# A change to a kernel

A Trainium2 kernel in raw Bass. Each change is traced through the code before it is run; then its result is given, and at the end why.

## The inputs

From the reference program:

~~~python
D_MODEL = 1024
BATCH = 1
SEQ = 512
DEPTH = 2
DEC_BATCH = 1
DEC_SEQ = 64
PAST_LEN = 256
CHUNK = 64
N_META = 16
Q_BLOCK = 128
N_A_LAYERS = DEPTH // 2
N_B_LAYERS = DEPTH - N_A_LAYERS
FOX_HEAD_DIM = 64
FOX_HEADS = D_MODEL // FOX_HEAD_DIM
FOX_WIDTH = FOX_HEADS * FOX_HEAD_DIM
MLA_HEADS = 16
MLA_NOPE = 64
MLA_ROPE = 32
MLA_V = 64
KV_RANK = D_MODEL // 4
Q_RANK = 3 * D_MODEL // 8
D_FF = 4 * D_MODEL
ROPE_BASE = 10000.0
RMS_EPS = 1e-6
NEG = -1e30
FOX_SCALE = FOX_HEAD_DIM ** -0.5
MLA_SCALE = (MLA_NOPE + MLA_ROPE) ** -0.5
kernel_name = 'yoco_fox_mla_streaming_encoder_step'
_drawn_inputs = setup_inputs
def setup_inputs(seed: int = 0) -> dict:
    key = jax.random.key(seed)
    ks = jax.random.split(key, 32)
    f32 = jnp.float32
    def nrm(k, shape, scale=1.0):
        return jax.random.normal(k, shape, f32) * scale
    return {
        'x_prompt': nrm(ks[0], (BATCH, SEQ, D_MODEL)),
        'x_sample': nrm(ks[1], (DEC_BATCH, DEC_SEQ, D_MODEL)),
        'cache_fox_k': nrm(ks[2], (N_A_LAYERS, DEC_BATCH, PAST_LEN, FOX_HEADS, FOX_HEAD_DIM)),
        'cache_fox_v': nrm(ks[3], (N_A_LAYERS, DEC_BATCH, PAST_LEN, FOX_HEADS, FOX_HEAD_DIM)),
        'cache_fox_logf': jax.nn.log_sigmoid(4.5 + nrm(ks[4], (N_A_LAYERS, DEC_BATCH, PAST_LEN, FOX_HEADS), 1.5)),
        'cache_mla_ckv': nrm(ks[5], (DEC_BATCH, PAST_LEN, KV_RANK)),
        'cache_mla_krope': nrm(ks[6], (DEC_BATCH, PAST_LEN, MLA_ROPE)),
        'meta_tokens': nrm(ks[7], (N_META, D_MODEL)),
        'norm_mix': 1.0 + nrm(ks[8], (DEPTH, D_MODEL), 0.02),
        'norm_ffn': 1.0 + nrm(ks[9], (DEPTH, D_MODEL), 0.02),
        'w_in_a': nrm(ks[10], (N_A_LAYERS, D_MODEL, 3 * FOX_WIDTH + FOX_HEADS), D_MODEL ** -0.5),
        'b_f': 3.0 + 3.0 * jax.random.uniform(ks[11], (N_A_LAYERS, FOX_HEADS), f32),
        'w_o_a': nrm(ks[12], (N_A_LAYERS, FOX_WIDTH, D_MODEL), FOX_WIDTH ** -0.5),
        'kv_norm': 1.0 + nrm(ks[13], (D_MODEL,), 0.02),
        'w_kv_down': nrm(ks[14], (D_MODEL, KV_RANK + MLA_ROPE), D_MODEL ** -0.5),
        'ckv_norm': 1.0 + nrm(ks[15], (KV_RANK,), 0.02),
        'w_kv_up': nrm(ks[16], (KV_RANK, MLA_HEADS * (MLA_NOPE + MLA_V)), KV_RANK ** -0.5),
        'w_q_down': nrm(ks[17], (N_B_LAYERS, D_MODEL, Q_RANK), D_MODEL ** -0.5),
        'q_norm': 1.0 + nrm(ks[18], (N_B_LAYERS, Q_RANK), 0.02),
        'w_q_up': nrm(ks[19], (N_B_LAYERS, Q_RANK, MLA_HEADS * (MLA_NOPE + MLA_ROPE)), Q_RANK ** -0.5),
        'w_o_b': nrm(ks[20], (N_B_LAYERS, MLA_HEADS * MLA_V, D_MODEL), (MLA_HEADS * MLA_V) ** -0.5),
        'w_up': nrm(ks[21], (DEPTH, D_MODEL, D_FF), D_MODEL ** -0.5),
        'w_down': nrm(ks[22], (DEPTH, D_FF, D_MODEL), D_FF ** -0.5),
        'final_norm': 1.0 + nrm(ks[23], (D_MODEL,), 0.02),
    }
def setup_inputs(seed=0):
    import zlib
    import numpy as np
    out = dict(_drawn_inputs(seed))
    spreads = {}
    factors = {'norm_mix': 2.867,
     'kv_norm': 2.77,
     'ckv_norm': 3.042,
     'q_norm': 8.0,
     'final_norm': 8.418,
     'cache_mla_ckv': 2.791,
     'cache_mla_krope': 4.05}
    for name, (base, spread) in spreads.items():
        noise = np.random.default_rng([zlib.crc32(name.encode()), seed]).standard_normal(out[name].shape)
        drawn = base * np.exp(spread * noise) if base else spread * noise
        out[name] = __import__('jax').numpy.asarray(drawn.astype(out[name].dtype))
    for name, factor in factors.items():
        out[name] = (out[name] * factor).astype(out[name].dtype)
    return out
~~~

## The kernel

This version passes the check below. Parts that the changes do not touch are left out, as marked.

~~~python
from contextlib import ExitStack
import concourse.bass as bass
from concourse import mybir
F32 = mybir.dt.float32
F32R = mybir.dt.float32r
ALU = mybir.AluOpType
ACT = mybir.ActivationFunctionType
AX = mybir.AxisListType
P = 128
D = 1024
KD = D // P
SEQ, SAM, META, PAST = 512, 64, 16, 256
T = SEQ + SAM + META
TX = SAM + META
# ... lines 15 to 17 left out
KEYS = T + PAST
HEADS, HD = 16, 64
PAIRS = HEADS // 2
ROPE = 32
# ... lines 22 to 29 left out
R_FOX, R_MLA = HD + 4, HD + ROPE
HEAD_ROWS = 2 * HD + 4
GROUPS = (6, 9)
TILE_ROWS = [P] * NT + [TX]
W_IN0 = 0
KVD0, QD0, KVU0, QU0, W_END = 12, 14, 16, 18, 22
# ... lines 36 to 45 left out
def build(nc, io):
    ctx = ExitStack()
    with ctx:
# ... lines 49 to 55 left out
        def at(name, shape, dt, offset):
            return nc.alloc_sbuf_tensor_at(name, shape, dt, offset=(offset + 31) // 32 * 32)
# ... lines 58 to 63 left out
        R_W = region(8 * HALF * 4)
        R_G = region(2 * KD * T * 4)
        R_O = region(2 * KD * T * 4)
# ... lines 67 to 70 left out
        R_WT = R_W + 4 * HALF * 4
        prob = [at(f"prob{c}", [P, P_N], F32, o) for c, o in enumerate((R_W, R_WT))]
        kh = [at(f"kh{c}", [P, KEYS], F32R, R_W + 8192 + 4096 * c) for c in range(2)]
        kl = [at(f"kl{c}", [R_MLA, KEYS], F32R, R_WT + 8192 + 4096 * c) for c in range(2)]
        pth = at("pth", [P, 2800], F32R, R_W + 16384)
# ... lines 76 to 81 stand in the diff
        natk = [None, [at(f"natk1_{i}", [P, 7, 4 * HD], F32, R_G + 9216 + 7168 * i) for i in range(2)]]
        natv_first = [at(f"natv_first{i}", [P, 7, P], F32, R_O + 28672 + 3584 * i) for i in range(2)]
        natv0 = [at(f"natv0_{i}", [P, 7, P], F32, R_G + 12736 + 3584 * i) for i in range(2)]
        vh = at("vh", [P, 2, 7, P], F32R, R_G + 23552)
        vl = at("vl", [P, 2, 7, P], F32R, R_G + 23552 + 7168)
        yT = at("yT", [P, KD, T1], F32, R_G)
        oh = at("oh", [P, PAIRS, T], F32R, R_O)
        ol = at("ol", [P, PAIRS, T], F32R, R_O + KD * T * 4)
# ... lines 90 to 95 left out
        AT = at("AT", [P, KEYS], F32R, R_O + 28672)
# ... lines 97 to 105 left out
        bh = at("bh", [P, 4, 4, TH], F32R, R_G)
        bl = at("bl", [P, 4, 4, TH], F32R, R_G + KD * T * 4)
# ... lines 108 to 114 left out
        ckvTh = at("ckvTh", [P, 2, KEYS], F32R, R_O)
# ... lines 116 to 154 left out
        krn = at("krn", [P, 7, ROPE], F32, R_G + 20000)
        zr = at("zr", [P, 5, ROPE], F32, keys)
        krt = at("krt", [P, 4, 5, ROPE // 2], F32, R_G + 21056)
# ... lines 158 to 162 left out
        kv_mla = nc.dram_tensor("kv_mla", (KEYS, HEADS * 2 * HD), F32, kind="Internal").ap()
        qT = nc.dram_tensor("q_turned", (HEADS * HEAD_ROWS, T), F32, kind="Internal").ap()
        kT = nc.dram_tensor("k_turned", (HEADS * HEAD_ROWS, KEYS), F32, kind="Internal").ap()
        qT3 = qT.rearrange("(h r) n -> h r n", r=HEAD_ROWS)
        kT3 = kT.rearrange("(h r) n -> h r n", r=HEAD_ROWS)
        ps = ctx.enter_context(nc.psum_tensor("ps", [P, 8, 512], F32))
        pf = ps[:, :, :].rearrange("p b c -> p (b c)")
        def sem(name):
            return ctx.enter_context(nc.semaphore(name))
# ... lines 172 to 177 left out
        hi_done, lo_done, half_used = sem("hi_done"), sem("lo_done"), sem("half_used")
# ... lines 179 to 184 left out
        wf_hi, wf_lo, f_ps, f_chain, f_exp, F_ps, F_ready = (sem(n) for n in (
            "wf_hi", "wf_lo", "f_ps", "f_chain", "f_exp", "F_ps", "F_ready"))
        blk_ps, blk_evac = sem("blk_ps"), sem("blk_evac")
        kt_ps, kt_hi, kt_lo, aug_ps, aug_ready, aug_out = (sem(n) for n in (
# ... lines 189 to 195 stand in the diff
        v_hi, v_split = sem("v_hi"), sem("v_split")
        s_ps, max_done, exp_done, recip_done, p_ready = (sem(n) for n in (
            "s_ps", "max_done", "exp_done", "recip_done", "p_ready"))
        g_ps, g_hi, g_lo = sem("g_ps"), sem("g_hi"), sem("g_lo")
        av_done, o_hi, o_lo, p_zero = sem("av_done"), sem("o_hi"), sem("o_lo"), sem("p_zero")
        wo_in, wo_hi, wo_lo, wo_ps = (sem(n) for n in ("wo_in", "wo_hi", "wo_lo", "wo_ps"))
# ... lines 202 to 216 left out
        def piece_shape(j):
            if j < KVD0:
                return 4, 512
            if KVD0 <= j < QD0:
# ... lines 221 to 226 left out
        def piece_gain(j, k):
            if j < KVD0:
# ... lines 229 to 284 left out
        def wait_tile(eng, b, t):
            if t < NT:
                eng.wait_ge(blk_ps, 4 * b + t + 1)
            else:
                eng.wait_ge(half_used, 2 * b + 2)
        def wait_lat(eng, n):
            if n < 28:
                eng.wait_ge(half_used, KVU0 + 1 + n // 14) if n % 14 == 13 else eng.wait_ge(lat_ps, n - n // 14 + 1)
            else:
                m = n - 28
                eng.wait_ge(half_used, QU0 + 1 + m // 5) if m % 5 == 4 else eng.wait_ge(lat_ps, 26 + m - m // 5 + 1)
# ... lines 296 to 351 left out
        S_BANK = [0, 1, 2, 0, 2]
        Z_BANK = [6, 7, 4]
        def logits(u):
            rows, n, b = TILE_ROWS[u], unit_keys(u)[1], S_BANK[u]
            if u == NT - 1:
                return ps[0:rows, b:b + 2, 0:n // 2], lambda row: row.rearrange("p (a c) -> p a c", a=2)
            return ps[0:rows, b, 0:n], lambda row: row
        P_PARTS = [(0, 0), (1, 0), (2, 0), (3, 0), (3, 1), (NT, 0)]
        def place(layer, h, what, k):
            if layer == 0 or (isinstance(h, int) and (h < 1 or h >= HEADS - 1)):
                return k
            return [0, 2, 4, 6, 7, 8][k] if what == "p" else 2 * k + 1
        def group_at(layer, h, q):
            if layer == 0:
                return h * 6 + (q - 6)
            if isinstance(h, int):
# ... lines 368 to 371 left out
        def qk_split(h):
            return group_at(1, h - 1, place(1, h - 1, "q", 2)) + 1 if isinstance(h, int) else h * 9 - 6
        def prep_group(q, slot):
            rq, rk = R_MLA, HD
            def copies(bank, q_, k_, pt):
                if q == 0:
                    return [(q_[slot][0:rq, 0:SEQ], ps[0:rq, bank, 0:SEQ])]
                if q == 1:
                    return [(k_[slot][0:rk, 0:336], ps[0:rk, bank, 0:336]),
                            (q_[slot][0:rq, SEQ:T], ps[0:rq, bank, 336:416])]
                return [(k_[slot][0:rk, 336:KEYS], ps[0:rk, bank, 0:SEQ])]
# ... lines 383 to 387 left out
            return pf[:, c:c + D].rearrange("p (k c) -> p k c", c=P)[:, :, 0:TILE_ROWS[t]]
        def two_banks(pair, n):
            return ps[:, 2 * pair:2 * pair + 2, 0:n // 2]
        def halves(ap):
# ... lines 392 to 397 stand in the diff
            return pf[:, 1024 * (t % 4):1024 * (t % 4) + D]
        block = ctx.enter_context(nc.Block())
        @block.sync
        def _(sp):
# ... lines 402 to 427 left out
            def load_wo(layer):
                sp.wait_ge(lo_done, KVD0 if layer == 0 else W_END)
                for m in range(KD):
                    sp.dma_start(wo_raw(m), wo_src(layer, m)).then_inc(wo_in, 16)
            def store_turned(g, hf, t):
# ... lines 433 to 435 left out
                for low in range(2):
                    for p in range(2):
                        dst = kT3[8 * hf + p:8 * hf + 8:2, HD * low:HD * low + HD, c:c + r].rearrange("a r n -> r a n")
                        src = kst[HD * p:HD * p + HD, g % 3, low, :].rearrange("r (a n) -> r a n", n=P)[:, :, 0:r]
                        sp.dma_start(dst, src.bitcast(F32)).then_inc(kt_out[g % 3], 16)
            for b, (kind, hf) in enumerate(BLOCKS):
# ... lines 442 to 449 left out
                for t in range(5):
# ... lines 451 to 453 left out
                    cols = slice(512 * hf, 512 * hf + 512)
                    src = stg[:, n % 4, :]
                    op, os_ = (ovp, ovs) if kind == "v" else (okp, oks)
                    if t < NT:
                        sp.dma_start(op[META + P * t:META + P * t + P, cols], src).then_inc(done, 16)
                    else:
                        sp.dma_start(os_[:, cols], src[0:SAM]).then_inc(done, 16)
                        sp.dma_start(op[0:META, cols], src[SAM:TX]).then_inc(done, 16)
                    for g, f, tt in turns(b, t):
                        store_turned(g, f, tt)
                    if b == 2 and t == 2:
                        sp.wait_ge(aug_ready, 1)
                        k_aug, q_aug = (AT[64 * i:64 * i + 64, :].bitcast(F32) for i in range(2))
                        for v in range(4):
                            sp.dma_start(kT3[:, 2 * HD + v, :], k_aug[16 * v:16 * v + 16, :]).then_inc(aug_out, 16)
                            sp.dma_start(qT3[:, 2 * HD + v, 0:SEQ], q_aug[16 * v:16 * v + 16, 336:KEYS]).then_inc(aug_out, 16)
# ... lines 470 to 482 stand in the diff
                sp.dma_start(nv[:, 5:7, :], io["cache_v"][:, c].rearrange("(t p) n -> p t n", p=P)).then_inc(nat_v[i], 16)
            for g, f, tt in turns(len(BLOCKS), 0):
                store_turned(g, f, tt)
            for j in range(PAIRS):
                sp.wait_ge(qt_lo, j + 1)
                for p in range(2):
                    for low in range(2):
                        sp.dma_start(qT3[2 * j + p, HD * (1 - low):HD * (1 - low) + HD, :],
                                     qst[HD * p:HD * p + HD, j % 3, low, :].bitcast(F32)).then_inc(qt_out[j % 3], 16)
                if j == 3:
                    for i in range(3):
                        sp.wait_ge(kt_out[i], 64 * len(range(i, 14, 3)))
# ... lines 495 to 502 stand in the diff
                    fox_v(0, 0, natv_first[0])
                    fox_v(1, 1, natv_first[1])
                if j == 5:
# ... lines 506 to 522 stand in the diff
                sp.dma_start(nk[:, 0:NT, :], kv_mla[0:SEQ, c].rearrange("(t p) n -> p t n", p=P)).then_inc(nat_qk[slot], 16)
                sp.dma_start(nk[0:TX, NT, :], kv_mla[SEQ:T, c]).then_inc(nat_qk[slot], 16)
                sp.dma_start(nk[:, 5:7, :], kv_mla[T:, c].rearrange("(t p) n -> p t n", p=P)).then_inc(nat_qk[slot], 16)
            def mla_q(j, slot):
                c = bass.ds(j * (2 * R_MLA), 2 * R_MLA)
                nq = natq[1][slot]
                sp.dma_start(nq[:, 0:NT, :], q_mla[0:SEQ, c].rearrange("(t p) n -> p t n", p=P)).then_inc(nat_qk[slot], 16)
                sp.dma_start(nq[0:TX, NT, :], q_mla[SEQ:T, c]).then_inc(nat_qk[slot], 16)
            def mlp_loads(layer):
# ... lines 532 to 547 left out
                with sp.Fori(0, NCH // 2 - 1) as i:
# ... lines 549 to 552 left out
                    sp.nop()
# ... lines 554 to 567 left out
            sp.wait_ge(half_used, KVU0)
# ... lines 569 to 582 left out
            for n in range(28):
                t, blk = (n % 14) // 2, 2 * (n // 14) + n % 2
                rows = P if t != NT else TX
                r0 = P * t if t <= NT else T + P * (t - 5)
                sp.wait_ge(lat_evac, n + 1)
                sp.dma_start(kv_mla[r0:r0 + rows, 512 * blk:512 * blk + 512],
                             stn[0:rows, n % 4, :]).then_inc(st_out[n % 4], 16)
# ... lines 590 to 605 left out
            with sp.Fori(0, PAIRS // 2 - 1) as i:
                for k in range(2):
                    sp.wait_ge(g_ps, i * 36 + (18 * k + 6 + 6 * HEADS))
                    mla_q(2 * i + (k + 2), k)
                    sp.wait_ge(v_split, i * 2 + (k + 1 + PAIRS))
# ... lines 611 to 623 left out
        def _(pool):
# ... lines 625 to 639 left out
            def normalise(layer, h, c, u):
                n = unit_keys(u)[1]
                rows = P if u < NT else TX
                off = P_OFF[u] + (64 if u < NT else 0)
                pool.wait_ge(recip_done, h * 5 + (5 * HEADS * layer + u + 1))
                g.tensor_tensor(prob[c][0:rows, off:off + n], prob[c][0:rows, off:off + n],
                                rs[0:rows, u:u + 1].to_broadcast([rows, n]), ALU.mult).then_inc(p_ready, 1)
# ... lines 647 to 653 stand in the diff
                        pool.wait_ge(nat_qk[slot], turn * 80 + 80)
                    if after_av:
                        pool.wait_ge(av_done, j * 2 + (HEADS * layer - 2))
# ... lines 657 to 663 stand in the diff
                if part == 0:
                    src, r, t = views[0]
                    g.tensor_tensor(vh[r, slot, NT, :].rearrange("p (h d) -> p h d", h=2), src.rearrange("p t h d -> p (t h) d"),
                                    ones[r, :].rearrange("p (h d) -> p h d", h=2), ALU.mult).then_inc(v_hi, 1)
                    for src, r, t in views[1:]:
                        g.tensor_copy(vh[r, slot, t, :].rearrange("p t (h d) -> p t h d", h=2), src).then_inc(v_hi, 1)
                    pool.wait_ge(v_hi, j * 3 + 3 + 3 * PAIRS * layer)
                    return
                for src, r, t in (views[0:1] + views[2:3] if part == 1 else views[1:2]):
                    i = g.tensor_tensor(vl[r, slot, t, :].rearrange("p t (h d) -> p t h d", h=2), src,
                                        vh[r, slot, t, :].bitcast(F32).rearrange("p t (h d) -> p t h d", h=2), ALU.subtract)
                if part == 2:
                    i.then_inc(v_split, 1)
            def attention(layer):
                def head(h, c):
                    for u in range(5):
                        normalise(layer, h, c, u)
                def head_and_v(h, c, j, slot, turn):
                    for u in range(3):
                        normalise(layer, h, c, u)
                        split_v(layer, j, slot, turn, u, True)
                    normalise(layer, h, c, 3)
                    normalise(layer, h, c, 4)
                for j in range(2):
                    if layer == 0:
# ... lines 689 to 695 stand in the diff
                    head(4 * i + 5, 1)
                    head_and_v(4 * i + 6, 0, 2 * i + 3, 1, i + 1)
                    head(4 * i + 7, 1)
            def weight_sum(layer, c, par, what, first=False):
# ... lines 700 to 747 left out
        def _(act):
            s = nc.scalar
            def hi(j):
                act.wait_ge(raw_in[j % 4], 16 * (j // 4 + 1))
                if j >= 4:
                    act.wait_ge(half_used, j - 3)
# ... lines 754 to 765 left out
            def wo_high(layer, m):
                act.wait_ge(wo_in, 128 * (layer + 1))
                if m == 0:
                    act.wait_ge(s_ps, 5 * (HEADS * layer + HEADS - 1))
                elif m == 1:
                    act.wait_ge(s_ps, 5 * HEADS * (layer + 1))
# ... lines 772 to 819 left out
            for b, (kind, hf) in enumerate(BLOCKS):
                for t in range(5):
# ... lines 822 to 832 left out
                    if b == 2 and t == 1:
                        act.wait_ge(aug_ps, 1)
                        s.activation(AT[:, 0:336], ps[:, 4, 0:336], ACT.Copy)
                        s.activation(AT[:, 336:KEYS], ps[:, 5, :], ACT.Copy).then_inc(aug_ready, 1)
# ... lines 837 to 855 left out
            def attention(layer):
                U0, G0, H0 = 5 * HEADS * layer, GROUPS[0] * HEADS * layer, HEADS * layer
                def exp(h, c, u):
                    n = unit_keys(u)[1]
                    rows = P if u < NT else TX
                    off = P_OFF[u] + (64 if u < NT else 0)
                    act.wait_ge(max_done, h * 5 + (U0 + u + 1))
                    src, form = logits(u)
                    s.activation(form(prob[c][0:rows, off:off + n]), src, ACT.Exp,
                                 bias=nmx[0:rows, u:u + 1], accum_out=sm[0:rows, u:u + 1]).then_inc(exp_done, 1)
                def group(h, q, what):
# ... lines 867 to 870 left out
                    dst, src = copies[-1]
                    s.activation(dst, src, ACT.Copy).then_inc(g_hi, 1)
# ... lines 873 to 876 left out
                def out(head, p, pair):
                    act.wait_ge(av_done, head + (H0 + 1))
                    s.activation(oh[64 * p:64 * p + 64, pair, :], pf[0:HD, 3072:3072 + T],
                                 ACT.Copy).then_inc(o_hi, 1)
                def fox_step(h, c, pair, first=False, last=False):
                    for u in range(2):
                        if not first:
                            turned(h, u)
                        elif u == 0:
                            act.wait_ge(half_used, KVD0 - 1)
# ... lines 887 to 921 left out
                step = mla_step if layer else fox_step
# ... lines 923 to 926 left out
                if layer == 0:
                    for i in range(3):
                        act.wait_ge(qt_out[i], 64 * len(range(i, PAIRS, 3)))
# ... lines 930 to 964 left out
            def operands(layer, gain):
# ... lines 966 to 970 left out
                def step(m, units):
                    k = m % 4
                    if m + 2 < KD:
                        wo_high(layer, m + 2)
                    act.wait_ge(x_ready, KD * (b - 1) + m + 1)
                    if m < 4:
                        s.activation(operand("B11", k, False, h), xT[:, m, first], ACT.Copy, scale=gain_of(m)).then_inc(op_hi, 1)
                        s.activation(pre[k][:, 1, 0:h], xT[:, m, second], ACT.Copy,
                                     scale=gN[:, gain + m:gain + m + 1]).then_inc(op_hi, 1)
                        square(b, m)
                        act.wait_ge(op_tmp, N_TMP * layer + TMP_COUNT["T1", k])
                        s.activation(operand("T1", k, False, h), pre[k][:, 0, 0:h], ACT.Copy).then_inc(op_hi, 1)
                    else:
                        s.activation(operand_pair("B21", k, False, h), halves(xT[:, m, 0:2 * h]), ACT.Copy,
                                     scale=gain_of(m)).then_inc(op_hi, 1)
                        act.wait_ge(op_tmp, N_TMP * layer + TMP_COUNT["T2", k])
                        s.activation(operand_pair("T2", k, False, h), t23[:, :, 0:h], ACT.Copy).then_inc(op_hi, 1)
                        square(b, m)
                    for u in units:
                        up_hi(layer, 0, 0, u, True)
                    if m >= 4:
                        act.wait_ge(op_tmp, N_TMP * layer + TMP_COUNT["T4", k])
                        s.activation(operand("T4", k, False, h), pre[k][:, 0, 0:h], ACT.Copy).then_inc(op_hi, 1)
# ... lines 994 to 1062 left out
            for f in range(2):
                act.wait_ge(zT_ps, f + 1)
                s.activation(ckvTh[:, f, :], pf[:, 1024 * f:1024 * f + KEYS], ACT.Copy).then_inc(zT_hi, 1)
# ... lines 1066 to 1111 left out
        def _(dve):
# ... lines 1113 to 1247 left out
            def query_lo(j):
                if j % 4 == 3:
                    dve.wait_ge(half_used, 10 + 2 * (j // 4))
# ... lines 1251 to 1258 left out
            def attention(layer):
                U0, G0, H0 = 5 * HEADS * layer, GROUPS[0] * HEADS * layer, HEADS * layer
                def row_max(h, u):
                    n = unit_keys(u)[1]
                    rows = P if u < NT else TX
                    dve.wait_ge(s_ps, h * 5 + (U0 + u + 1))
                    v.tensor_reduce(nmx[0:rows, u:u + 1], logits(u)[0], AX.XY if u == NT - 1 else AX.X, ALU.max,
                                    negate=True).then_inc(max_done, 1)
                def recip(h, u):
                    rows = P if u < NT else TX
                    dve.wait_ge(exp_done, h * 5 + (U0 + u + 1))
                    v.reciprocal(rs[0:rows, u:u + 1], sm[0:rows, u:u + 1]).then_inc(recip_done, 1)
                def group(h, q, what):
# ... lines 1272 to 1277 left out
                    v.tensor_tensor(dst, src, hi_part.bitcast(F32), ALU.subtract).then_inc(g_lo, 1)
# ... lines 1279 to 1282 left out
                def out(head, p, pair):
                    rows = slice(64 * p, 64 * p + 64)
                    dve.wait_ge(o_hi, head + (H0 + 1))
# ... lines 1286 to 1354 left out
                def clear_prob():
                    dve.wait_ge(half_used, KVD0 - 1 if layer == 0 else W_END)
# ... lines 1357 to 1370 left out
                step = mla_step if layer else fox_step
# ... lines 1372 to 1404 left out
            def operands(layer, gain):
# ... lines 1406 to 1414 left out
                def step(m, units):
                    k = m % 4
                    dve.wait_ge(wo_ps, KD * layer + m + 1)
                    a = halves(xT[:, m, 0:n])
                    v.tensor_tensor(a, a, two_banks(m % 2, n), ALU.add).then_inc(x_ready, 1)
                    dve.wait_ge(x_ready, KD * (b - 1) + m + 1)
                    def weights():
                        if m + 2 < KD:
                            wo_low(layer, m + 2)
                        for u in units:
                            up_lo(layer, 0, 0, u, True)
                    if m < 4:
                        hi_ready("B12", k)
                        v.scalar_tensor_tensor(pre[k][:, 0, 0:h], xT[:, m, first], gain_of(m), pre[k][:, 1, 0:h],
                                               ALU.mult, ALU.add).then_inc(op_tmp, 1)
                        v.scalar_tensor_tensor(operand("B11", k, True, h), xT[:, m, first], gain_of(m),
                                               operand("B11", k, False, h).bitcast(F32), ALU.mult, ALU.subtract).then_inc(op_lo, 1)
                        weights()
                        hi_ready("T1", k)
                        tmp_ready("T1", k)
                        v.tensor_tensor(operand("T1", k, True, h), pre[k][:, 0, 0:h],
                                        operand("T1", k, False, h).bitcast(F32), ALU.subtract).then_inc(op_lo, 1)
                    else:
                        x22 = xT[:, m, second].unsqueeze(1).to_broadcast([P, 2, h])
                        if k:
                            dve.wait_ge(op_lo, N_LO * layer + LO_COUNT["T4", k - 1])
                        v.scalar_tensor_tensor(t23[:, :, 0:h], x22, gain_of(m), pre[k][:, :, 0:h],
                                               ALU.mult, ALU.add).then_inc(op_tmp, 1)
                        hi_ready("B21", k)
                        v.scalar_tensor_tensor(operand_pair("B21", k, True, h), halves(xT[:, m, 0:2 * h]), gain_of(m),
                                               operand_pair("B21", k, False, h).bitcast(F32), ALU.mult, ALU.subtract).then_inc(op_lo, 1)
                        tmp_ready("T2", k)
                        hi_ready("T2", k)
                        v.tensor_tensor(operand_pair("T2", k, True, h), t23[:, :, 0:h],
                                        operand_pair("T2", k, False, h).bitcast(F32), ALU.subtract).then_inc(op_lo, 1)
                        v.scalar_tensor_tensor(pre[k][:, 0, 0:h], xT[:, m, first], gain_of(m), t23[:, 0, 0:h],
                                               ALU.mult, ALU.subtract).then_inc(op_tmp, 1)
                        weights()
                        hi_ready("T4", k)
                        tmp_ready("T4", k)
                        v.tensor_tensor(operand("T4", k, True, h), pre[k][:, 0, 0:h],
                                        operand("T4", k, False, h).bitcast(F32), ALU.subtract).then_inc(op_lo, 1)
# ... lines 1457 to 1559 left out
            for zi in range(10):
# ... lines 1561 to 1565 left out
                else:
                    dve.wait_ge(half_used, QD0 if zi < 5 else KVU0)
# ... lines 1568 to 1639 left out
        def _(pe):
# ... lines 1641 to 1685 left out
            def turn_keys(g, hf, t):
# ... lines 1687 to 1693 left out
                for a in range(4):
                    src = stg[0:r, (5 * (2 + hf) + t) % 4, P * a:P * a + P] if t <= NT else \
# ... lines 1696 to 1698 left out
            for b in range(len(BLOCKS)):
                for t in range(5):
# ... lines 1701 to 1716 left out
                    i.then_inc(blk_ps if t < NT else half_used, 1)
# ... lines 1718 to 1769 left out
            def query_block(j):
# ... lines 1771 to 1775 left out
                for k in range(KD):
# ... lines 1777 to 1781 left out
                    c = slice(P * (j % 4), P * (j % 4) + P)
# ... lines 1783 to 1787 left out
                    if j % 4 == 3 and k == 3:
                        i.then_inc(half_used, 1)
                i.then_inc(half_used if j % 4 == 3 else q_ps, 1)
            for j in range(PAIRS - 1):
                query_block(j)
            def attention(layer):
                U0, G0, H0 = 5 * HEADS * layer, GROUPS[0] * HEADS * layer, HEADS * layer
                R = R_FOX if layer == 0 else R_MLA
                m0 = MD * layer
                def scores(h, c, u):
                    k0, n = unit_keys(u)
                    rows = P if u < NT else TX
                    q0 = P * u
                    before = [-1, -1, 0, 2, 3][u] + U0
# ... lines 1802 to 1808 stand in the diff
                    mk0 = n - P if u < NT else 0
                    mcol = m0 if u < NT else m0 + P
                    parts = 2 if u == NT - 1 else 1
                    for part in range(parts):
                        bank = S_BANK[u] + part
                        c0, c1 = n // parts * part, n // parts * (part + 1)
                        out = ps[0:rows, bank, 0:c1 - c0]
                        kk = slice(k0 + c0, k0 + c1)
                        mm(out, passes[0][0], passes[0][1][:, kk], True, False)
                        if c1 > mk0:
                            te.matmul(ps[0:rows, bank, max(mk0 - c0, 0):c1 - c0], idr[:, 0:rows],
                                      mask[:, mcol + max(c0 - mk0, 0):mcol + c1 - mk0], start=False, stop=False,
                                      skip_group_check=True)
                        for a, b in passes[1:]:
                            i = mm(out, a, b[:, kk], False, b is passes[-1][1] and a is passes[-1][0])
                    i.then_inc(s_ps, 1)
                def free_bank(h, q):
                    if not (isinstance(h, int) and group_at(layer, h, q) + G0 < 3):
# ... lines 1827 to 1845 left out
                def prep(h, g, nxt_c, nat):
# ... lines 1847 to 1856 left out
                    elif g == 1:
# ... lines 1858 to 1860 left out
                        i = te.transpose(ps[0:R, bank, 336:416], nq[0:TX, NT, qc:qc + R], ident[0:TX, 0:TX])
# ... lines 1862 to 1865 left out
                def weighted_v(head, part, groups, pair, vs, p):
                    d = slice(HD * p, HD * p + HD)
                    pe.wait_ge(g_lo, groups)
                    if part == 0:
                        pe.wait_ge(v_split, pair + (PAIRS * layer + 1))
                        if not (isinstance(head, int) and head + H0 < 1):
                            pe.wait_ge(o_lo, head + H0)
                    if part < 3:
                        ptv_h = pth[:, 0:2560].rearrange("p (b q) -> p b q", q=512)
                        ptv_l = ptl[:, 0:2560].rearrange("p (b q) -> p b q", q=512)
                        for b in ((0, 2, 1), (0, 2), (3, 4, 1))[part]:
                            t, rows = (NT, TX) if b == 0 else (b - 1, P)
                            first_q = 0 if part == 0 else 256
                            q0, q1 = max(first_q, P * max(b - 1, 0)), first_q + 256
                            out = pf[0:HD, 3072 + q0:3072 + q1]
                            pr_h, pr_l = ptv_h[0:rows, b, q0:q1], ptv_l[0:rows, b, q0:q1]
                            te.matmul(out, vh[0:rows, vs, t, d], pr_h, start=(b == 0), stop=False, skip_group_check=True)
                            te.matmul(out, vh[0:rows, vs, t, d], pr_l, start=False, stop=False, skip_group_check=True)
                            te.matmul(out, vl[0:rows, vs, t, d], pr_h, start=False, stop=(b == 1), skip_group_check=True)
                        return
                    for b, (t, rows) in enumerate(((5, P), (6, P), (NT, TX))):
                        out = ps[0:HD, 7, 0:TX]
                        c0 = 2560 + TX * b
                        te.matmul(out, vh[0:rows, vs, t, d], pth[0:rows, c0:c0 + TX], start=(b == 0), stop=False)
                        te.matmul(out, vh[0:rows, vs, t, d], ptl[0:rows, c0:c0 + TX], start=False, stop=False)
                        i = te.matmul(out, vl[0:rows, vs, t, d], pth[0:rows, c0:c0 + TX], start=False, stop=(b == 2))
                    i.then_inc(av_done, 1)
                def rest(h, part, pair, vs, p):
                    groups = p_split(layer, h - 1, 4 if part < 3 else 5) + G0
# ... lines 1895 to 1901 stand in the diff
                        scores(h, c, 3)
                        scores(h, c, 4)
# ... lines 1904 to 1910 stand in the diff
                    scores(h, c, 2)
                    if second:
                        rest(h, 1, pair - 1, 1 - nat, c)
                        rest(h, 2, pair - 1, 1 - nat, c)
                    p_turn(h, c, 2)
                    if second:
                        rest(h, 3, pair - 1, 1 - nat, c)
# ... lines 1918 to 1922 left out
                    weighted_v(h - 1, 0, p_split(layer, h, 1) + G0, pair if c else pair - 1, nat if c else 1 - nat, 1 - c)
                def mla_step(h, c, pair, nat, turn=0, first=False, last=False):
                    second = not (isinstance(h, int) and h < 2)
                    for u in range(5):
# ... lines 1927 to 1937 left out
                        if second and u < 2:
                            for part in ((1, 2), (3,))[u]:
                                rest(h, part, pair - 1, 1 - nat, c)
                        if u == 4 and not first:
                            p_turn(h, c, 5)
                            weighted_v(h - 1, 0, p_split(layer, h, 1) + G0, pair if c else pair - 1, nat if c else 1 - nat, 1 - c)
                step = mla_step if layer else fox_step
# ... lines 1945 to 1949 left out
                pe.wait_ge(masks_ready, 2)
                if layer == 1:
                    pe.wait_ge(nat_qk[0], 80)
                    for g in range(3):
# ... lines 1954 to 1964 stand in the diff
                    if k0 == 0:
                        pe.wait_ge(wo_lo, KD * layer + 1)
                        pe.wait_ge(exp_done, U0 + 5 * HEADS - 1)
                        pe.wait_ge(o_lo, H0 + HEADS - 2)
                    n = T if layer == 0 else T1
                    return transposed(0, wo_half(wuh, 0), wo_half(wul, 0), slice(0, P), oh, ol, KD, n, k0, k1)
                for k in range(6):
                    p_turn(HEADS, 0, k)
                    if k < 3:
                        rest(HEADS, k + 1, PAIRS - 1, 1, 0)
                    if k == 4:
                        wo_first(0, 2)
                        weighted_v(HEADS - 1, 0, p_split(layer, HEADS, 1) + G0, PAIRS - 1, 1, 1)
                wo_first(2, PAIRS - 1)
                for part in (1, 2, 3):
                    weighted_v(HEADS - 1, part, p_split(layer, HEADS, 4 if part < 3 else 5) + G0, PAIRS - 1, 1, 1)
                pe.wait_ge(o_lo, H0 + HEADS)
                wo_first(PAIRS - 1, PAIRS).then_inc(wo_ps, 1)
            def out_projection(layer):
# ... lines 1984 to 1986 left out
                for m in range(1, KD):
# ... lines 1988 to 1990 left out
                    i = transposed(m % 2, wo_half(wuh, m), wo_half(wul, m), slice(0, P), oh, ol, KD, n)
                    i.then_inc(wo_ps, 1)
            def transposed(pair, w_h, w_l, c, x_h, x_l, k_n, n, k0=0, k1=None):
                for k in range(k0, k_n if k1 is None else k1):
                    for p, (w, x) in enumerate(((w_h, x_h), (w_h, x_l), (w_l, x_h))):
                        for t in range(2):
                            i = te.matmul(ps[:, 2 * pair + t, 0:n // 2], w[:, k, c], x[:, k, t * (n // 2):(t + 1) * (n // 2)],
# ... lines 1998 to 2065 left out
            for zi in range(10):
# ... lines 2067 to 2080 left out
                i.then_inc(z_ps if t < NT else half_used, 1)
# ... lines 2082 to 2091 left out
            for n in range(28):
# ... lines 2093 to 2103 left out
                i.then_inc(half_used if n % 14 == 13 else lat_ps, 1)
# ... lines 2105 to 2115 left out
            for n in range(20):
# ... lines 2117 to 2124 left out
                i.then_inc(half_used if t == NT else lat_ps, 1)
# ... lines 2126 to 2171 left out
    for layer in range(2):
# ... lines 2173 to 2216 left out
~~~

## The check

Each version is built for the chip and then run in the instruction-level simulator with its race detector on. The run must end, and the outputs must be finite and agree with the reference within bounds. A version can fail by a data race, a semaphore race, a deadlock, NaN or inf, wrong values, a read of memory that it has not written, or a refusal by the build. The simulator fills memory that was never written with NaN and refuses most reads of bytes that still belong to an earlier tile.

## Change 1, to the kernel above

~~~diff
--- before.py
+++ after.py
@@ -76,6 +76,10 @@
         ptl = at("ptl", [P, 2800], F32R, R_WT + 16384)
         qh = [at(f"qh{c}", [P, T], F32R, R_W + 27584 + 2368 * c) for c in range(2)]
         ql = [at(f"ql{c}", [R_MLA, T], F32R, R_WT + 27584 + 2368 * c) for c in range(2)]
+        kh.append(at("kh2", [P, KEYS], F32R, R_G))
+        kl.append(at("kl2", [P, KEYS], F32R, R_G + 3392))
+        qh.append(at("qh2", [P, T], F32R, R_G + 6784))
+        ql.append(at("ql2", [P, T], F32R, R_G + 9152))
         xgh = at("xgh", [P, KD, T], F32R, R_G)
         xgl = at("xgl", [P, KD, T], F32R, R_G + KD * T * 4)
         natq = [None, [at(f"natq1_{i}", [P, 5, 2 * R_MLA], F32, R_G + 3840 * i) for i in range(2)]]
@@ -189,7 +193,7 @@
             "kt_ps", "kt_hi", "kt_lo", "aug_ps", "aug_ready", "aug_out"))
         kt_out, qt_out = [sem(f"kt_out{i}") for i in range(3)], [sem(f"qt_out{i}") for i in range(3)]
         q_ps, q_tmp, qt_hi, qt_lo, rq_ps, rq_ready = (sem(n) for n in ("q_ps", "q_tmp", "qt_hi", "qt_lo", "rq_ps", "rq_ready"))
-        kq_in = [sem("kq_in0"), sem("kq_in1")]
+        kq_in = [sem(f"kq_in{i}") for i in range(3)]
         st_out = [sem(f"st_out{i}") for i in range(4)]
         lg_out = sem("lg_out")
         nat_qk, nat_v = [sem("nat_qk0"), sem("nat_qk1")], [sem("nat_v0"), sem("nat_v1")]
@@ -392,6 +396,8 @@
             return ap.rearrange("p (a b) -> p a b", a=2)
         def q_banks(j):
             return j % 2 if j < 6 else j - 4
+        def key_slot(h):
+            return (1, 0, 2)[h % 3]
         def turned_view(ap, r):
             return ap.rearrange("p (a n) -> p a n", n=P)[:, :, 0:r]
         def y_tile(t):
@@ -470,13 +476,13 @@
                             sp.dma_start(qT3[:, 2 * HD + v, SEQ:T], q_aug[16 * v:16 * v + 16, PAST:336]).then_inc(aug_out, 16)
             def fox_head(h, c):
                 r = h * HEAD_ROWS
-                sp.dma_start(kh[c][0:HD, :].bitcast(F32), kT[bass.ds(r, HD), :]).then_inc(kq_in[c], 16)
-                sp.dma_start(kh[c][HD:P, :].bitcast(F32), kT[bass.ds(r, HD), :]).then_inc(kq_in[c], 16)
-                sp.dma_start(qh[c][:, :].bitcast(F32), qT[bass.ds(r, P), :]).then_inc(kq_in[c], 16)
-                sp.dma_start(kl[c][0:R_FOX, :].bitcast(F32), kT[bass.ds(r + HD, R_FOX), :]).then_inc(kq_in[c], 16)
-                sp.dma_start(ql[c][0:R_FOX, :].bitcast(F32), qT[bass.ds(r + HD, R_FOX), :]).then_inc(kq_in[c], 16)
+                sp.dma_start(kh[c][0:HD, :].bitcast(F32), kT[r:r + HD, :]).then_inc(kq_in[c], 16)
+                sp.dma_start(kh[c][HD:P, :].bitcast(F32), kT[r:r + HD, :]).then_inc(kq_in[c], 16)
+                sp.dma_start(qh[c][:, :].bitcast(F32), qT[r:r + P, :]).then_inc(kq_in[c], 16)
+                sp.dma_start(kl[c][0:R_FOX, :].bitcast(F32), kT[r + HD:r + HD + R_FOX, :]).then_inc(kq_in[c], 16)
+                sp.dma_start(ql[c][0:R_FOX, :].bitcast(F32), qT[r + HD:r + HD + R_FOX, :]).then_inc(kq_in[c], 16)
             def fox_v(j, i, nv):
-                c = bass.ds(j * P, P)
+                c = slice(j * P, j * P + P)
                 sp.dma_start(nv[:, 0:NT, :], ovp[META:, c].rearrange("(t p) n -> p t n", p=P)).then_inc(nat_v[i], 16)
                 sp.dma_start(nv[0:SAM, NT, :], ovs[:, c]).then_inc(nat_v[i], 16)
                 sp.dma_start(nv[SAM:TX, NT, :], ovp[0:META, c]).then_inc(nat_v[i], 16)
@@ -495,8 +501,8 @@
                     sp.wait_ge(aug_out, 192)
                     sp.wait_ge(qt_out[0], 64)
                     sp.wait_ge(half_used, 10)
-                    fox_head(0, 0)
-                    fox_head(1, 1)
+                    fox_head(0, key_slot(0))
+                    fox_head(1, key_slot(1))
                 if j == 4:
                     for i in range(4):
                         sp.wait_ge(st_out[i], stored(i, N_BLK))
@@ -506,17 +512,15 @@
                     load_wo(0)
             for i in range(3):
                 sp.wait_ge(qt_out[i], 64 * len(range(i, PAIRS, 3)))
-            with sp.Fori(0, PAIRS // 2 - 1) as i:
-                for k in range(2):
-                    for c in range(2):
-                        sp.wait_ge(s_ps, i * 20 + (10 * k + 5 * c + 5))
-                        fox_head(4 * i + (2 * k + c + 2), c)
-                    sp.wait_ge(v_split, i * 2 + (k + 1))
-                    fox_v(2 * i + (k + 2), k, natv0[k])
-                sp.nop()
-            for c in range(2):
-                sp.wait_ge(s_ps, 5 * (HEADS - 3 + c))
-                fox_head(HEADS - 2 + c, c)
+            for h in range(2, HEADS):
+                if h == 2:
+                    sp.wait_ge(half_used, KVD0)
+                else:
+                    sp.wait_ge(s_ps, 5 * (h - 2))
+                fox_head(h, key_slot(h))
+                if h % 2 == 0 and h >= 4:
+                    sp.wait_ge(v_split, h // 2 - 1)
+                    fox_v(h // 2, h // 2 % 2, natv0[h // 2 % 2])
             def mla_kv(j, slot):
                 c = bass.ds(j * (4 * HD), 4 * HD)
                 nk = natk[1][slot]
@@ -647,7 +651,7 @@
             def split_v(layer, j, slot, turn, part, after_av=False):
                 if part == 0:
                     if layer == 0:
-                        if isinstance(j, int):
+                        if j < 2:
                             pool.wait_ge(half_used, KVD0)
                         pool.wait_ge(nat_v[slot], turn * 64 + 64)
                     else:
@@ -657,7 +661,7 @@
                 views = []
                 for t0, t1, rows in ((NT, 5, TX), (0, NT, P), (5, 7, P)):
                     if layer == 0:
-                        src = (natv_first if isinstance(j, int) else natv0)[slot][0:rows, t0:t1, :].rearrange("p t (h d) -> p t h d", h=2)
+                        src = (natv_first if j < 2 else natv0)[slot][0:rows, t0:t1, :].rearrange("p t (h d) -> p t h d", h=2)
                     else:
                         src = natk[1][slot][0:rows, t0:t1, :].rearrange("p t (h d) -> p t h d", h=2)[:, :, :, HD:2 * HD]
                     views.append((src, slice(0, rows), slice(t0, t1)))
@@ -689,7 +693,14 @@
                         head(j, j)
                     for part in range(3):
                         split_v(layer, j, j, 0, part)
-                for h in range(0 if layer else 2, 4):
+                if layer == 0:
+                    for h in range(2, HEADS):
+                        if h % 2 == 0 and h >= 4:
+                            head_and_v(h, 0, h // 2, h // 2 % 2, h // 4)
+                        else:
+                            head(h, h % 2)
+                    return
+                for h in range(4):
                     head(h, h % 2)
                 with pool.Fori(0, PAIRS // 2 - 1) as i:
                     head_and_v(4 * i + 4, 0, 2 * i + 2, 0, i + 1)
@@ -1802,7 +1813,8 @@
                     if not (isinstance(h, int) and h * 5 + before < 1):
                         pe.wait_ge(exp_done, h * 5 + before)
                     if layer == 0:
-                        passes = [(qh[c][:, q0:q0 + rows], kh[c]), (ql[c][0:R, q0:q0 + rows], kl[c][0:R])]
+                        i = key_slot(h)
+                        passes = [(qh[i][:, q0:q0 + rows], kh[i]), (ql[i][0:R, q0:q0 + rows], kl[i][0:R])]
                     else:
                         a_h, a_l = qh[c][0:R, q0:q0 + rows], ql[c][0:R, q0:q0 + rows]
                         passes = [(a_h, kh[c][0:R]), (a_h, kl[c][0:R]), (a_l, kh[c][0:R])]
@@ -1895,7 +1907,7 @@
                     weighted_v(h - 2, part, groups, pair, vs, p)
                 def fox_step(h, c, pair, nat, turn=0, first=False, last=False):
                     if first:
-                        pe.wait_ge(kq_in[c], 80)
+                        pe.wait_ge(kq_in[key_slot(0)], 80)
                         for u in range(3):
                             scores(h, c, u)
                         query_block(PAIRS - 1)
@@ -1904,7 +1916,7 @@
                         return
                     second = not (isinstance(h, int) and h < 2)
                     p_turn(h, c, 0)
-                    pe.wait_ge(kq_in[c], pair * 80 + 80)
+                    pe.wait_ge(kq_in[key_slot(h)], 80 * (h // 3) + 80)
                     scores(h, c, 0)
                     p_turn(h, c, 1)
                     scores(h, c, 1)
@@ -1954,11 +1966,15 @@
                         prep(-1, g, 0, 0)
                 step(0, 0, 0, 0, first=True)
                 step(1, 1, 0, 0)
-                with pe.Fori(0, PAIRS // 2 - 1) as i:
-                    step(4 * i + 2, 0, 2 * i + 1, 1)
-                    step(4 * i + 3, 1, 2 * i + 1, 1, i + 1)
-                    step(4 * i + 4, 0, 2 * i + 2, 0)
-                    step(4 * i + 5, 1, 2 * i + 2, 0, i + 1)
+                if layer == 0:
+                    for h in range(2, HEADS - 2):
+                        step(h, h % 2, h // 2, h // 2 % 2)
+                else:
+                    with pe.Fori(0, PAIRS // 2 - 1) as i:
+                        step(4 * i + 2, 0, 2 * i + 1, 1)
+                        step(4 * i + 3, 1, 2 * i + 1, 1, i + 1)
+                        step(4 * i + 4, 0, 2 * i + 2, 0)
+                        step(4 * i + 5, 1, 2 * i + 2, 0, i + 1)
                 step(HEADS - 2, 0, PAIRS - 1, 1)
                 step(HEADS - 1, 1, PAIRS - 1, 1, last=True)
                 def wo_first(k0, k1):
~~~

### Trace

1. The hunks in order.
   - Four new tensors are placed in `R_G`: `kh2`, `kl2`, `qh2`, `ql2`.
   - `kq_in` grows from two semaphores to three.
   - `key_slot(h)` maps h%3 = 0, 1, 2 to slots 1, 0, 2.
   - `fox_head` and `fox_v` use plain slices instead of `bass.ds`.
   - The first two loads go through `key_slot`.
   - The SP `Fori` for heads 2 to 15 becomes a Python loop with new waits.
   - Pool: two `isinstance(j, int)` tests become `j < 2`, and its layer 0 loop is unrolled.
   - PE: `scores` and the `kq_in` waits use `key_slot`, and the layer 0 loop is unrolled.

2. Space. `KEYS` is 592 + 256 = 848, so 3392 bytes; T is 592, so 2368 bytes. `kh2` takes 0..3392, `kl2` 3392..6784, `qh2` 6784..9152 and `ql2` 9152..11520 of `R_G`. All four offsets are multiples of 32. `natv0` starts at 12736 and `vh` at 23552, so neither is touched. `natq1`, `natk1`, `yT` and `bh` are used after layer 0's attention by their names and printed uses. Some placements in lines 90 to 162 are left out, so a hidden layer 0 tenant of those bytes cannot be excluded from the print.

3. Does slot 2 overwrite live data? `xgh` at `R_G` covers 18944 bytes and is read by the query blocks. The first write is `fox_head(2, 2)`, behind `sp.wait_ge(half_used, KVD0)`, with KVD0 = 12. `query_block(7)` adds one at k == 3 and one on its last matmul; j = 3 brings the count to 10, j = 7 to 12. The Trainium skill states that matmuls complete in program order, so 12 means every read of `xgh` by the query blocks is over. The engines that wrote `xgh` are ordered before those matmuls.

4. Can that wait hang? SP has already passed `sp.wait_ge(qt_lo, j + 1)` for j = 7, which needs `query_block(7)`. Of the key loads, PE needs before that block only `kq_in[key_slot(0)]`, that is `kq_in[1]` at 80, loaded at j == 3. No cycle there.

5. First loads. Head 0 now goes to slot 1 and head 1 to slot 0, both under the same `half_used` 10 wait. The set of bytes written then is the same as before, only swapped between the two heads. PE reads head 0 with i = 1 and head 1 with i = 0, matching the loads.

6. Reuse of the slots. Head h takes the slot of head h-3. h = 3 waits `s_ps` 5, so head 0 has finished all five units. h = 4 waits 10, freeing head 1's slot 0. h = 5 waits 15, freeing head 2's slot 2. h = 9 waits 35, covering heads 0 to 6, and head 6 held slot 1. h = 15 waits 65, covering heads 0 to 12, and head 12 held slot 1. The increment sits on the last matmul of each unit, so the reads are over.

7. `kq_in` counts. Each `fox_head` makes five increments of 16 on one semaphore, 80 in all. PE waits `80 * (h // 3) + 80`: head 2 on `kq_in[2]` 80; head 3 on `kq_in[1]` 160; head 14 on `kq_in[2]` 400 (heads 2, 5, 8, 11, 14); head 15 on `kq_in[1]` 480 (0, 3, 6, 9, 12, 15). Could a later load's early increments meet an earlier wait, the hazard the Trainium skill warns of for DMAs sharing a semaphore? The next load in a slot is issued only after `s_ps` shows head h-3 scored, and that scoring followed PE's full wait. So only one load per semaphore is in flight.

8. Contents of slot 2. `kh2` gets rows 0..64 and 64..128, `qh2` all 128, `kl2` and `ql2` rows 0..R_FOX = 68. `scores` reads `kh[i]` whole and R = 68 rows of the low parts. Every read row is written. The DRAM sources `kT`, `qT` are complete: `kt_out`, `aug_out` and all `qt_out` are waited on before head 2.

9. V loads. Old pairs 2..7 used `natv0[k]` with `v_split` 1..6. New: h = 4 waits `v_split` 1 and loads pair 2 into slot 0; h = 6 waits 2 for pair 3 in slot 1; h = 8 waits 3, so pair 2 has been split before pair 4 overwrites slot 0; h = 14 waits 6 for pair 7. Pool turn is h // 4: pair 2 waits 128, pair 3 waits 128, pair 4 waits 192, pair 7 (h = 14) waits 256 with four loads in its slot. These agree. The slot `natv0` is first written after step 3's wait.

10. Deadlock through `v_split`. At h = 14 SP needs pair 5 split, which Pool does inside head 10, after units 0, 1 and 2 are normalised. Heads 10 to 13 are loaded by then, so PE can score 10 and feed it. The split also needs `av_done` 8, heads 0 to 7. At h = 4, the split of pair 0 comes from Pool's opening loop with `natv_first`, loaded earlier. SP's stop delays only head h+1; nothing needed sits behind it.

11. Pool. In layer 0 j is now always an integer, and `j < 2` picks `natv_first` for 0 and 1 only, `natv0` after. The test is inside the layer 0 branches, so layer 1's symbolic j never meets it. Heads 2..15 come in order, c = h%2, slot = pair%2, as the old loop gave. The early `return` skips only the layer 1 loops printed after it.

12. PE unrolled. The range 2..13 gives pair h // 2 and nat h // 2 % 2: head 2 pair 1 nat 1, head 5 pair 2 nat 0, head 13 pair 6 nat 0, equal to the old calls. `turn` falls to 0, and the printed parts of `fox_step` do not use it; lines 1918 to 1922 are left out. Do `isinstance(h, int)` tests misfire for larger integers? `second` tests h < 2; `before` tests h * 5 + before < 1; `free_bank` tests a group below 3, while h = 2 gives at least 6; `weighted_v` tests below 1. `place` returns k at once for layer 0. In `scores`, `i = key_slot(h)` is overwritten by the matmul before `i.then_inc(s_ps, 1)`.

13. The tail of layer 0. `wo_high` for m == 0 waits `s_ps` 75 only, which assumes that head 15 does not use the bytes it overwrites. Formerly head 15 was in slot 1 and head 14 in slot 0. Now `key_slot(15)` is 1, head 14 is in slot 2 and head 13 in slot 0. At 75, slot 0 is finished and slot 1 is still held by head 15, as before. m == 1 waits 80. The rotated order (1, 0, 2) preserves this. ACT's writes to `R_G` in `operands` wait on `x_ready`, which follows `wo_ps` and so PE's reads of slot 2 for head 14.

14. Weighing. No fault is found. The riskiest new access is the DMA into `kh2` over `xgh`, closed by `sp.wait_ge(half_used, KVD0)`. What remains is a hidden tenant of `R_G` 0..11520 or an unseen use in the omitted lines. The forecast is a pass.

Verdict before the run: it passes the check (chance of passing: 87 in 100).

### Result

The version passed the check. It also gave the right result on a Trainium2 chip.

## Why change 1 passed

A near version failed with a data race:

~~~text
RaceCondition: Single-core race (core 0)
WRITE(wuh_98) without proper synchronization with prior op READ(kh0_55) which is PE instruction #1987, but this WRITE is only synchronized with PE instructions through #1983.
Prior Instruction I-8755 :  PE Matmult wait:S[exp_done]>=74 out=[dt.float32@ps_set+512:[[4096, 128], [1, 272]]] in=[dt.float32r@kh0_55_set+320:[[848, 128], [1, 272]], dt.float32r@qh0_61_set+128:[[592, 128], [1, 128]]] start_tensor_calc=True stop_tensor_calc=False tile_size=(128, 128) tile_position=(0, 0) 
[cut]
~~~

From that version to this one:

~~~diff
--- before.py
+++ after.py
@@ -397,4 +397,6 @@
         def q_banks(j):
             return j % 2 if j < 6 else j - 4
+        def key_slot(h):
+            return (1, 0, 2)[h % 3]
         def turned_view(ap, r):
             return ap.rearrange("p (a n) -> p a n", n=P)[:, :, 0:r]
@@ -500,6 +502,6 @@
                     sp.wait_ge(qt_out[0], 64)
                     sp.wait_ge(half_used, 10)
-                    fox_head(0, 0)
-                    fox_head(1, 1)
+                    fox_head(0, key_slot(0))
+                    fox_head(1, key_slot(1))
                 if j == 4:
                     for i in range(4):
@@ -516,5 +518,5 @@
                 else:
                     sp.wait_ge(s_ps, 5 * (h - 2))
-                fox_head(h, h % 3)
+                fox_head(h, key_slot(h))
                 if h % 2 == 0 and h >= 4:
                     sp.wait_ge(v_split, h // 2 - 1)
@@ -1812,5 +1814,5 @@
                         pe.wait_ge(exp_done, h * 5 + before)
                     if layer == 0:
-                        i = h % 3
+                        i = key_slot(h)
                         passes = [(qh[i][:, q0:q0 + rows], kh[i]), (ql[i][0:R, q0:q0 + rows], kl[i][0:R])]
                     else:
@@ -1906,5 +1908,5 @@
                 def fox_step(h, c, pair, nat, turn=0, first=False, last=False):
                     if first:
-                        pe.wait_ge(kq_in[0], 80)
+                        pe.wait_ge(kq_in[key_slot(0)], 80)
                         for u in range(3):
                             scores(h, c, u)
@@ -1915,5 +1917,5 @@
                     second = not (isinstance(h, int) and h < 2)
                     p_turn(h, c, 0)
-                    pe.wait_ge(kq_in[h % 3], 80 * (h // 3) + 80)
+                    pe.wait_ge(kq_in[key_slot(h)], 80 * (h // 3) + 80)
                     scores(h, c, 0)
                     p_turn(h, c, 1)
~~~

The place that could most easily have broken is the end of layer 0, where the output weights reuse the key buffers. For m == 0, `wo_high` waits `act.wait_ge(s_ps, 5 * (HEADS * layer + HEADS - 1))`, which is 75 in layer 0. That covers heads 0 to 14, so head 15 may still be scoring. The write is safe only if head 15 does not use the slot that it covers.

In this version `return (1, 0, 2)[h % 3]` puts head 15 in slot 1, head 13 in slot 0 and head 14 in slot 2. The passing kernel also had head 15 in slot 1.

The near version used `fox_head(h, h % 3)`, so head 15 sat in slot 0. Its message names WRITE(`wuh_98`) against READ(`kh0_55`) by PE #1987, with order known only through #1983. The read waits `exp_done` >= 74 and starts at `qh0_61` +128. That is head 15, unit 1: 15 * 5 - 1 = 74 and q0 = 128. The writer is likely `wo_high` for m == 0; the placement of `wuh` is not printed, but the message shows it overlaps `kh0`.

The deciding rule comes from the message: a write by one compute engine over bytes that another compute engine is still reading needs a wait that covers that reader.

The trace in hindsight. The forecast was right. Step 13 decided it: m == 0 waits 75, and the order (1, 0, 2) keeps head 15 in slot 1. The near run confirms that slot 0 is the one overwritten.

Step 10 is false at "delays only head h+1": the stop also holds back `fox_v(h // 2, ...)` and every later load. The conclusion stands, since pair h // 2 is not needed for the `v_split` being awaited. Step 1 is false at "The SP `Fori` for heads 2 to 15": that `Fori` loaded heads 2 to 13, and a separate `for c in range(2)` loop loaded heads 14 and 15. The new Python loop replaces both, so nothing later in the trace changes.

Step 13 guessed that the m == 0 write stays off slot 1, because the placement of `wuh` is left out. Steps 2 and 12 left doubts about hidden tenants of `R_G` and the left-out lines 1918 to 1922; the pass settles them for the simulator, and the right result on the chip fits it.

To carry over. When buffer rotation goes from two slots to three, check which slot the last item lands in against any later overwrite whose wait is one item short of the end.
